# A change to a kernel

A Trainium2 kernel in Tile for eight cores. Each change is traced through the code before it is run; then its result is given, and at the end why.

## The inputs

From the reference program:

~~~python
D_MODEL = 1024
BATCH = 1
SEQ = 256
DEPTH = 1
N_MEM = 256
EPS = 1e-6
GLA_HEADS = 4
GLA_DK = D_MODEL // 16
GLA_DV = D_MODEL // 8
GLA_RANK = 16
GLA_GATE_NORMALIZER = 16.0
GLA_CHUNK = 64
MOBA_HEADS = 4
MOBA_DH = D_MODEL // 16
MOBA_BLOCK = 256
MOBA_TOPK = 3
MOBA_QBLOCK = 128
MEM_HEADS = 4
MEM_DH = D_MODEL // 16
GLA_QK_W = GLA_HEADS * GLA_DK
GLA_V_W = GLA_HEADS * GLA_DV
MOBA_W = MOBA_HEADS * MOBA_DH
MEM_W = MEM_HEADS * MEM_DH
D_MIX = GLA_V_W + MOBA_W + MEM_W
IN_SPLITS = (GLA_QK_W, GLA_QK_W, GLA_V_W, GLA_V_W, GLA_RANK, MOBA_W, MOBA_W, MOBA_W, MEM_W)
D_IN = sum(IN_SPLITS)
N_GROUPS = 4
EXPERTS_PER_GROUP = 8
N_EXPERTS = N_GROUPS * EXPERTS_PER_GROUP
MOE_TOPK = 2
MOE_FF = D_MODEL // 2
MOE_BLOCK = 128
kernel_name = 'hymba_gla_moba_mem_hmoe_layer'
_drawn_inputs = setup_float32
def setup_float32(seed: int = 0) -> dict:
    key = jax.random.key(0)
    ks = jax.random.split(key, 24)
    L = DEPTH
    def nrm(k, shape, fan_in):
        return jax.random.normal(k, shape, jnp.float32) * fan_in ** -0.5
    def gain(k, shape):
        return 1.0 + 0.02 * jax.random.normal(k, shape, jnp.float32)
    return {
        'x': jax.random.normal(ks[0], (BATCH, SEQ, D_MODEL), jnp.float32),
        'mem': jax.random.normal(ks[1], (BATCH, N_MEM, D_MODEL), jnp.float32),
        'attn_norm_g': gain(ks[2], (L, D_MODEL)),
        'mem_norm_g': gain(ks[3], (L, D_MODEL)),
        'w_in': nrm(ks[4], (L, D_MODEL, D_IN), D_MODEL),
        'w_gla_gk': nrm(ks[5], (L, GLA_RANK, GLA_QK_W), GLA_RANK),
        'b_gla_gk': 0.1 * jax.random.normal(ks[6], (L, GLA_QK_W), jnp.float32),
        'gla_out_norm_g': gain(ks[7], (L, GLA_DV)),
        'moba_q_norm_g': gain(ks[8], (L, MOBA_DH)),
        'moba_k_norm_g': gain(ks[9], (L, MOBA_DH)),
        'w_mem_kv': nrm(ks[10], (L, D_MODEL, 2 * MEM_W), D_MODEL),
        'mem_q_norm_g': gain(ks[11], (L, MEM_DH)),
        'mem_k_norm_g': gain(ks[12], (L, MEM_DH)),
        'w_out': nrm(ks[13], (L, D_MIX, D_MODEL), D_MIX),
        'ffn_norm_g': gain(ks[14], (L, D_MODEL)),
        'w_router_group': nrm(ks[15], (L, D_MODEL, N_GROUPS), D_MODEL),
        'b_router_group': 0.01 * jax.random.normal(ks[16], (L, N_GROUPS), jnp.float32),
        'w_router_expert': nrm(ks[17], (L, N_GROUPS, D_MODEL, EXPERTS_PER_GROUP), D_MODEL),
        'b_router_expert': 0.01 * jax.random.normal(ks[18], (L, N_GROUPS, EXPERTS_PER_GROUP), jnp.float32),
        'w_gate': nrm(ks[19], (L, N_EXPERTS, D_MODEL, MOE_FF), D_MODEL),
        'w_up': nrm(ks[20], (L, N_EXPERTS, D_MODEL, MOE_FF), D_MODEL),
        'w_down': nrm(ks[21], (L, N_EXPERTS, MOE_FF, D_MODEL), MOE_FF),
    }
def setup_float32(seed=0):
    import zlib
    import numpy as np
    out = dict(_drawn_inputs(seed))
    spreads = {}
    factors = {'mem_norm_g': 8.0,
     'gla_out_norm_g': 25.131,
     'moba_q_norm_g': 29.929,
     'moba_k_norm_g': 29.432,
     'mem_q_norm_g': 8.0,
     'mem_k_norm_g': 8.0,
     'b_router_group': 62.178,
     'b_router_expert': 25.006,
     'b_gla_gk': 2.903,
     'ffn_norm_g': 8.0}
    for name, (base, spread) in spreads.items():
        noise = np.random.default_rng([zlib.crc32(name.encode()), seed]).standard_normal(out[name].shape)
        drawn = base * np.exp(spread * noise) if base else spread * noise
        out[name] = jnp.asarray(drawn.astype(out[name].dtype))
    for name, factor in factors.items():
        out[name] = (out[name] * factor).astype(out[name].dtype)
    return out
def setup_inputs():
    return {k: jnp.asarray(v).astype(jnp.bfloat16) for k, v in setup_float32(0).items()}
~~~

## The kernel

This version passes the check below. Parts that the changes do not touch are left out, as marked.

~~~python
import numpy as np
import concourse.bass as bass
from concourse import mybir
F32 = mybir.dt.float32
BF = mybir.dt.bfloat16
U8 = mybir.dt.uint8
ALU = mybir.AluOpType
ACT = mybir.ActivationFunctionType
AX = mybir.AxisListType
EPS = 1e-6
NEG = -1.0e30
G8 = [list(range(8))]
CAP = 32
CAP = 32
ORDERED = {mybir.EngineType.PE, mybir.EngineType.Activation, mybir.EngineType.DVE, mybir.EngineType.Pool}
# ... lines 16 to 23 left out
def kernel(tc, ins, outs):
    nc = tc.nc
    V, S, P, T = nc.vector, nc.scalar, nc.gpsimd, nc.tensor
# ... lines 27 to 31 left out
    def behind(later, earlier):
        tc.add_manual_dep(later.ins, earlier.ins.name, NS, reason="order")
    with tc.sbuf_pool(name="sb", bufs=1) as sb, tc.psum_pool(name="pp", bufs=8) as pp:
        def ps(shape, dt=F32, name="ps"):
            return pp.tile(shape, dt, name=name, tag="bank")
        cur = [sb]
        def st(shape, dt, name):
            return cur[0].tile(shape, dt, name=name, tag=name)
        def flat(a):
            return a.rearrange("p a b -> p (a b)")
        pro = tc.manual_schedule(engines=ORDERED)
        pro.__enter__()
        x_sb = st([128, 2, 1024], BF, "x_sb")
        gst = st([8, 128], BF, "gst")
        S.dma_start(out=x_sb[:, 0], in_=ins["x"][0, 0:128])
        nc.sync.dma_start(out=x_sb[:, 1], in_=ins["x"][0, 128:256])
# ... lines 48 to 62 stand in the diff
        P.affine_select(out=trib[:], in_=onesb[:], pattern=[[1, 128]], compare_op=ALU.is_gt, fill=0.0, base=0, channel_multiplier=-1)
        iot = st([128, 32], F32, "iot")
        P.iota(iot[:], pattern=[[1, 32]], base=1000, channel_multiplier=0, allow_small_or_imprecise_dtypes=True)
        if CAP < 32:
            P.memset(iot[:, CAP:32], -5000.0)
        bmask = st([128, 4], F32, "bmask")
# ... lines 69 to 146 stand in the diff
        gh_b = st([128, 2, 64], BF, "gh_b")
        def late_small():
            for b in range(2):
                P.dma_start(out=gh_b[:, b], in_=ins["ffn_norm_g"][0].rearrange("(b r j) -> b r j", b=2, r=8)[b, bass.ds(pid, 1)].rearrange("o j -> (o j)").partition_broadcast(128))
            P.dma_start(out=brb[:, 0:4], in_=ins["b_router_group"][0].partition_broadcast(128))
            P.dma_start(out=brb[:, 4:36], in_=ins["b_router_expert"][0].rearrange("g e -> (g e)").partition_broadcast(128))
        def w_in(c0, n):
            return ins["w_in"][0, :, bass.ds(c0, n)].rearrange("(k p) c -> p k c", p=128)
        def proj_T(pt, W, nt, k):
            for i, a in enumerate((nt.hi, nt.lo)):
                T.matmul(pt, lhsT=W[:, k], rhs=a[k][:], start=(k == 0 and i == 0), stop=(k == 7 and i == 1))
        def proj_tok(pt, W, nt, t):
            for k in range(8):
                for i, a in enumerate((nt.hi, nt.lo)):
                    T.matmul(pt, lhsT=a[k][:, 128 * t:128 * t + 128], rhs=W[:, k], start=(k == 0 and i == 0), stop=(k == 7 and i == 1))
        class Router:
            def load(self):
                self.wrg = st([128, 8, 4], BF, "wrg")
                self.wre = st([128, 4, 64], BF, "wre")
                self.gf = st([128, 8], BF, "gf")
                P.dma_start(out=self.wrg[:], in_=ins["w_router_group"][0].rearrange("(p k) g -> p k g", k=8))
                P.dma_start(out=self.wre[:], in_=ins["w_router_expert"][0].rearrange("g (p k) e -> p g (k e)", k=8))
                P.dma_start(out=self.gf[:], in_=ins["ffn_norm_g"][0].rearrange("(p k) -> p k", k=8))
            def prep(self):
                self.wrh = st([128, 8, 36], BF, "wrh")
                self.wrl = st([128, 8, 36], BF, "wrl")
                wf = st([128, 8, 36], F32, "wf")
                gf = st([128, 8], F32, "gff")
                P.tensor_copy(gf[:], self.gf[:])
                P.tensor_tensor(wf[:, :, 0:4], self.wrg[:], gf[:].unsqueeze(2).to_broadcast([128, 8, 4]), ALU.mult)
                for g in range(4):
                    P.tensor_tensor(wf[:, :, 4 + 8 * g:12 + 8 * g], self.wre[:, g].rearrange("p (k e) -> p k e", k=8), gf[:].unsqueeze(2).to_broadcast([128, 8, 8]), ALU.mult)
                P.tensor_copy(self.wrh[:], wf[:])
                P.tensor_tensor(self.wrl[:], wf[:], self.wrh[:], ALU.subtract)
                self.own = [st([128, 36], BF, "wown%d" % i) for i in range(2)]
                for i, w in enumerate((self.wrh, self.wrl)):
                    P.tensor_copy(self.own[i][:], w[:, bass.ds(pid, 1), :].rearrange("p o c -> p (o c)"))
            def fold_pe(self, wor):
                wv8 = wor[:].rearrange("p (d k) -> p d k", k=8)
                for k in range(8):
                    T.transpose(self.wtp[:, k], wv8[:, :, k], identb[:])
            def fold_ev(self, evac):
                self.wt = st([128, 8, 128], BF, "wt")
                evac(self.wt[:], self.wtp[:])
            def combine(self, wcp):
                self.combine_pe(wcp)
                self.combine_ev(wcp)
            def combine_pe(self, wcp):
                for k in range(8):
                    for i, w in enumerate((self.wrh, self.wrl)):
                        T.matmul(wcp[:], lhsT=self.wt[:, k], rhs=w[:, k], start=(k == 0 and i == 0), stop=(k == 7 and i == 1))
            def combine_ev(self, wcp):
                self.wc = st([128, 36], F32, "wc")
                V.tensor_copy(self.wc[:], wcp[:])
            def logits(self, mx):
                lgp = ps([128, 2, 36], F32, "lgp")
                for t in range(2):
                    tt = slice(128 * t, 128 * t + 128)
                    for i in range(2):
                        T.matmul(lgp[:, t], lhsT=x8T[:, tt], rhs=self.own[i][:], start=i == 0, stop=False)
                    T.matmul(lgp[:, t], lhsT=mx[:, tt], rhs=self.wc[:], start=False, stop=True)
                V.tensor_copy(msgl[:], lgp[:])
        def out_proj(mb, wor):
            m5 = msg1[:].rearrange("p r (t b j) -> p r t b j", t=2, b=2)
            for t in range(2):
                for b in range(2):
                    po = ps([128, 512], F32, "po")
                    T.matmul(po[:], lhsT=mb[:, 128 * t:128 * t + 128], rhs=wor[:, 512 * b:512 * b + 512], start=True, stop=True)
                    (V.tensor_copy if b else S.copy)(m5[:, :, t, b], po[:].rearrange("p (r j) -> p r j", r=8))
        chain = [None]
        def after(d):
            if chain[0] is not None:
                tc.add_manual_dep(d.ins, chain[0].name, NS, reason="order")
            chain[0] = d.ins
# ... lines 221 to 225 left out
        def load(o, i):
            d = after(nc.sync.dma_start(out=o, in_=i))
            if len(bulk) >= 3:
                tc.add_manual_dep(d.ins, bulk[-3].ins.name, SY, reason="throttle")
            bulk.append(d)
        pieces = []
        for e in range(4):
            for b in range(2):
                for w, n in ((wg, "w_gate"), (wu, "w_up")):
                    pieces.append((w[64 * b:64 * b + 64, e], ins[n][0, e].rearrange("(b r j) f -> b j r f", b=2, r=8)[b]))
        for hh in range(2):
            for e in range(4):
                cs = slice(512 * hh, 512 * hh + 512)
                pieces.append((wd[:, e, :, cs], ins["w_down"][0, e, :, cs].rearrange("(k p) f -> p k f", p=128)))
# ... lines 240 to 246 stand in the diff
            wrr = st([128, 8, 128], BF, "wrr")
            wor = st([128, 1024], BF, "wor")
            wgk_b = st([16, 64], BF, "wgk_b")
            bgk_b = st([64, 1], BF, "bgk_b")
            gob = st([128, 1], BF, "gob")
            rt = Router()
            nc.sync.dma_start(out=wlr[:, :, 0:16], in_=ins["w_in"][0, :, 1536:1552].rearrange("(k p) c -> p k c", p=128))
# ... lines 254 to 265 stand in the diff
            P.memset(sgn[0:64], 1.0 / 16)
# ... lines 267 to 274 stand in the diff
            for t in range(2):
# ... lines 276 to 386 stand in the diff
            mem_sb = st([128, 2, 1024], BF, "mem_sb")
            gsm = st([8, 128], BF, "gsm")
            wq2 = st([128, 8, 128], BF, "wq2")
            wkv = st([128, 8, 128], BF, "wkv")
            wmm = st([128, 8, 128], BF, "wmm")
            wor = st([128, 1024], BF, "wor")
            rt = Router()
            for t in range(2):
                nc.sync.dma_start(out=mem_sb[:, t], in_=ins["mem"][0, 128 * t:128 * t + 128])
            nc.sync.dma_start(out=gsm[:], in_=ins["mem_norm_g"][0].rearrange("(k p) -> k p", k=8))
            for o, c0 in ((wq2[:, :, 0:64], 1552), (wq2[:, :, 64:128], 2320), (wkv[:, :, 0:64], 1808), (wkv[:, :, 64:128], 2064)):
                nc.sync.dma_start(out=o, in_=w_in(h * 64 + c0, 64))
            for i in range(2):
                nc.sync.dma_start(out=wmm[:, :, 64 - 64 * i:128 - 64 * i], in_=ins["w_mem_kv"][0, :, bass.ds(h * 64 + 256 * i, 64)].rearrange("(k p) c -> p k c", p=128))
# ... lines 401 to 421 stand in the diff
            P.tensor_tensor(gqk[:], gqf[:, 0:1], gqf[:, 1:2], ALU.mult)
# ... lines 423 to 462 stand in the diff
            s2 = [ps([128, 256], F32, "s2")]
            rt.wtp = ps([128, 8, 128], BF, "wtp")
            s2.append(ps([128, 256], F32, "s2"))
            vp = [ps([128, 2, 64], F32, "vp") for i in range(2)]
# ... lines 467 to 510 stand in the diff
                nms.append(st([128, 1], F32, "nm%d" % i))
                dens.append(st([128, 1], F32, "den%d" % i))
                prs.append(st([128, n], F32, "pr%d" % i))
            def soft_a(i):
                src, n, sc = segs[i]
                V.tensor_reduce(nms[i][:], src, AX.X, ALU.max, negate=True)
                if sc is None:
                    S.activation(prs[i][:], src, ACT.Exp, bias=nms[i][:, 0:1], accum_out=dens[i][:])
                else:
                    V.tensor_scalar(nms[i][:], nms[i][:], sc, None, ALU.mult)
                    S.activation(prs[i][:], src, ACT.Exp, bias=nms[i][:, 0:1], scale=sc, accum_out=dens[i][:])
            def soft_b(i):
                V.reciprocal(dens[i][:], dens[i][:])
                V.tensor_scalar(prs[i][:], prs[i][:], dens[i][:, 0:1], None, ALU.mult)
            vs = st([128, 2, 2, 64], F32, "vs")
            wcp = ps([128, 36], F32, "wcp")
            pts = [ps([128, 384 if i == 0 else 256], F32, "pt") for i in range(3)]
            pTs = [st([128, 384 if i == 0 else 256], F32, "pTs%d" % i) for i in range(3)]
            oT = ps([128, 256], F32, "oT")
            oT2 = ps([128, 256], F32, "oT2")
# ... lines 531 to 537 stand in the diff
            S.copy(vT[0:64], mkv[0:64])
            for t in range(2):
# ... lines 540 to 546 stand in the diff
            T.transpose(pts[0][:, 0:128], prs[0][:], ident[:])
            for j in range(2):
# ... lines 549 to 555 stand in the diff
                T.matmul(oT[0:64, 128:256], lhsT=vs[:, 0, j], rhs=pTs[0][:, 128 + 128 * j:256 + 128 * j], start=j == 0, stop=j == 1)
            soft_b(2)
            rt.combine_pe(wcp)
            soft_b(3)
            for i in range(2):
                for j in range(2):
                    T.transpose(pts[1 + i][:, 128 * j:128 * j + 128], prs[2 + i][:, 128 * j:128 * j + 128], ident[:])
            S.copy(pTs[1][:], pts[1][:])
            V.tensor_copy(pTs[2][:], pts[2][:])
            S.copy(mb[0:64], oT[0:64])
            for i in range(2):
                for j in range(2):
                    T.matmul(oT2[64:128, 128 * i:128 * i + 128], lhsT=vs[:, 1, j], rhs=pTs[1 + i][:, 128 * j:128 * j + 128], start=j == 0, stop=j == 1)
            V.tensor_copy(mx[0:64], oT[0:64])
            rt.combine_ev(wcp)
            S.copy(mb[64:128], oT2[64:128])
            V.tensor_copy(mx[64:128], oT2[64:128])
            out_proj(mb, wor)
            rt.logits(mx)
        cur[0] = sb
        chain[0] = cmp.cond_inst
        for o, i in pieces[3:]:
            load(o, i)
# ... lines 579 to 584 left out
        with tc.collective(replica_groups=G8, shared_outs=[alll[:]], sems=1, stream="l") as cc:
            (recv,) = cc.sems
            cc.remote_dma_broadcast_einops(alll[:], flat(msgl[:]), remote_sem=recv, repeat="R p f -> S p R f")
            cc.wait_inc(recv, 16, acquire=[alll[:]])
        xp = ps([128, 2, 128], F32, "xp")
        T.matmul(flat(xp[:]), lhsT=identb[:], rhs=xsh[:].rearrange("p t b j -> p (t b j)"), start=True, stop=False)
        for r in range(8):
            T.matmul(flat(xp[:]), lhsT=identb[:], rhs=all1[:, r], start=False, stop=r == 7)
# ... lines 593 to 595 left out
        V.tensor_tensor(msg2[:, 0:128].bitcast(BF).rearrange("p (t c) -> p t c", t=2), xp[:], gh_b[:].rearrange("p b j -> p (b j)").unsqueeze(1).to_broadcast([128, 2, 128]), ALU.mult)
# ... lines 597 to 710 left out
        def overflow(mc):
            acc = st([128, 8, 2, 2, 64], F32, "acc")
            V.memset(acc[:], 0.0)
            with tc.For_i(CAP, mc, CAP):
# ... lines 715 to 749 left out
                tr = ps([128, 256], BF, "tr")
# ... lines 751 to 799 left out
        cur[0] = sb
# ... lines 801 to 816 left out
~~~

## The check

Each version is built for the chip and then run in the instruction-level simulator with its race detector on. The run must end, and the outputs must be finite and agree with the reference within bounds. A version can fail by a data race, a semaphore race, a deadlock, NaN or inf, wrong values, a read of memory that it has not written, or a refusal by the build. The simulator fills memory that was never written with NaN and refuses most reads of bytes that still belong to an earlier tile. Tile gives a tile its slot at its first write; tiles of one tag take their slots in the order in which the code first writes them, while other ready work may be reordered; a deadlock over slots is found when the kernel is built. The race detector takes semaphore waits and drains, with what follows from them, as order. Queue order serves between TensorE's matmuls and transposes, except in the row-tile case below; on another engine it does not order a compute instruction's write after an earlier compute instruction's read, whatever the distance. It also counts as data races, when nothing orders them, two engines on one PSUM bank and 32-partition quadrant, reads included; two matmuls from different row tiles of one tiling mode into one bank and quadrant; and two Pool instructions in which different Q7 cores both read or both write the same 16 partitions, the cores being counted from each operand's start partition. A wait on an engine's compute instruction covers its earlier compute instructions. Most reads of SBUF or PSUM bytes last written under another tensor's name are refused, padding included.

## Change 1, to the kernel above

~~~diff
--- before.py
+++ after.py
@@ -48,15 +48,71 @@
         nc.sync.dma_start(out=gst[0:8], in_=ins["attn_norm_g"][0].rearrange("(k p) -> k p", k=8))
         dum = st([128, 512], BF, "dum")
         V.memset(dum[:], 0.0)
+        wlr = st([128, 8, 32], BF, "wlr")
+        V.memset(wlr[:], 0.0)
+        identb = st([128, 128], BF, "identb")
+        P.memset(identb[:], 0.0)
+        P.affine_select(out=identb[:], in_=identb[:], pattern=[[-1, 128]], compare_op=ALU.not_equal, fill=1.0, base=0, channel_multiplier=1)
         pid = nc.partition_id()
         S.preload_act_table_set("natural_log_exp_and_others")
-        wlr = st([128, 8, 32], BF, "wlr")
-        V.memset(wlr[:], 0.0)
         epst = st([128, 1], F32, "epst")
         P.memset(epst[:], EPS)
         ident = st([128, 128], F32, "ident")
         P.memset(ident[:], 0.0)
         P.affine_select(out=ident[:], in_=ident[:], pattern=[[-1, 128]], compare_op=ALU.not_equal, fill=1.0, base=0, channel_multiplier=1)
+        dps = ps([128, 512], F32, "dps")
+        def warm(n, o):
+            for _ in range(n):
+                T.matmul(o, lhsT=dum[:, 0:128], rhs=dum[:, 0:o.shape[1]], start=True, stop=True)
+        warm(3, dps[:])
+        def gains(src, name):
+            gp_ = ps([128, 8], BF, "gtp")
+            T.transpose(gp_[:], src[:], identb[0:8, 0:8])
+            g = st([128, 8], F32, name)
+            V.tensor_copy(g[:], gp_[:])
+            return g
+        def rsqrt(o, v, scale, name):
+            ln = st(list(v.shape), F32, name + "_ln")
+            S.activation(ln[:], v, ACT.Ln, bias=epst[0:v.shape[0], 0:1], scale=scale)
+            S.activation(o, ln[:], ACT.Exp, scale=-0.5)
+        junk = st([128, 1024], BF, "junk")
+        junk2 = st([128, 1024], BF, "junk2")
+        class NT:
+            def __init__(self, src, name):
+                self.src = src
+                self.hi = [st([128, 256], BF, name + "h%d" % k) for k in range(8)]
+                self.lo = [st([128, 256], BF, name + "l%d" % k) for k in range(8)]
+                self.tp = [ps([128, 2, 256], BF, "tp") for b in range(4)]
+            def ev(self, k):
+                g, tp = self.gT[:, k:k + 1], self.tp[k // 2][:, k % 2]
+                S.activation(self.hi[k][:], tp, ACT.Copy, scale=g)
+                V.scalar_tensor_tensor(self.lo[k][:], tp, g, self.hi[k][:], ALU.mult, ALU.subtract)
+            def tr(self, k, t):
+                T.transpose(self.tp[k // 2][:, k % 2, 128 * t:128 * t + 128], self.src[:, t, 128 * k:128 * k + 128], identb[:])
+        EVEN, ODD = (0, 2, 4, 6), (1, 3, 5, 7)
+        xsh = st([128, 2, 2, 64], BF, "xsh")
+        xs8 = st([128, 2, 128], BF, "xs8")
+        x8T = st([128, 256], BF, "x8T")
+        ssx = st([128, 3], F32, "ssx")
+        rsx = st([128, 2], F32, "rsx")
+        V.scalar_tensor_tensor(junk2[:], x_sb[:, 1], 1.0, x_sb[:, 1], ALU.mult, ALU.mult, accum_out=ssx[:, 1:2])
+        S.activation(junk[:, 0:512], x_sb[:, 0, 0:512], ACT.Square, accum_out=ssx[:, 0:1])
+        V.scalar_tensor_tensor(junk2[:, 512:1024], x_sb[:, 0, 512:1024], 1.0, x_sb[:, 0, 512:1024], ALU.mult, ALU.mult, accum_out=ssx[:, 2:3])
+        gtp = ps([128, 8], BF, "gtp")
+        nt = NT(x_sb, "x")
+        for k in range(8):
+            nt.tr(k, 1)
+        T.transpose(gtp[:], gst[:], identb[0:8, 0:8])
+        for k in EVEN + ODD:
+            nt.tr(k, 0)
+        nt.gT = st([128, 8], F32, "gx")
+        V.tensor_copy(nt.gT[:], gtp[:])
+        V.tensor_tensor(ssx[:, 0:1], ssx[:, 0:1], ssx[:, 2:3], ALU.add)
+        for k in EVEN:
+            nt.ev(k)
+        rsqrt(rsx[:], ssx[:, 0:2], 1.0 / 1024, "rsx")
+        for k in ODD:
+            nt.ev(k)
         onesb = st([128, 128], BF, "onesb")
         P.memset(onesb[:], 1.0)
         trib = st([128, 128], BF, "trib")
@@ -69,78 +125,11 @@
         P.memset(bmask[:], 1.0)
         P.affine_select(out=bmask[:], in_=bmask[:], pattern=[[-32, 4]], compare_op=ALU.is_ge, fill=0.0, base=0, channel_multiplier=1)
         P.affine_select(out=bmask[:], in_=bmask[:], pattern=[[32, 4]], compare_op=ALU.is_ge, fill=0.0, base=31, channel_multiplier=-1)
-        dps = ps([128, 512], F32, "dps")
-        def warm(n, o):
-            for _ in range(n):
-                T.matmul(o, lhsT=dum[:, 0:128], rhs=dum[:, 0:o.shape[1]], start=True, stop=True)
-        warm(8, dps[:])
-        def gains(src, name):
-            gp_ = ps([128, 8], BF, "gtp")
-            T.transpose(gp_[:], src[:], identb[0:8, 0:8])
-            g = st([128, 8], F32, name)
-            V.tensor_copy(g[:], gp_[:])
-            return g
-        def rsqrt(o, v, scale, name):
-            ln = st(list(v.shape), F32, name + "_ln")
-            S.activation(ln[:], v, ACT.Ln, bias=epst[0:v.shape[0], 0:1], scale=scale)
-            S.activation(o, ln[:], ACT.Exp, scale=-0.5)
-        junk = st([128, 1024], BF, "junk")
-        junk2 = st([128, 1024], BF, "junk2")
-        def stats(src, name):
-            ss = st([128, 2], F32, name + "ss")
-            S.activation(junk[:], src[:, 0], ACT.Square, accum_out=ss[:, 0:1])
-            V.scalar_tensor_tensor(junk2[:], src[:, 1], 1.0, src[:, 1], ALU.mult, ALU.mult, accum_out=ss[:, 1:2])
-            return ss
-        def diag(ss, name):
-            rs = st([128, 2], F32, name + "rs")
-            rsqrt(rs[:], ss[:], 1.0 / 1024, name)
-            dh = [st([128, 128], BF, name + "dh%d" % t) for t in range(2)]
-            dl = [st([128, 128], BF, name + "dl%d" % t) for t in range(2)]
-            for t in range(2):
-                if name == "m":
-                    S.activation(dh[t][:], identb[:], ACT.Copy, scale=rs[:, t:t + 1])
-                else:
-                    V.tensor_scalar(dh[t][:], identb[:], rs[:, t:t + 1], None, ALU.mult)
-                V.scalar_tensor_tensor(dl[t][:], ident[:], rs[:, t:t + 1], dh[t][:], ALU.mult, ALU.subtract)
-            return dh, dl
-        class NT:
-            def __init__(self, src, dd, gT, name):
-                self.src, self.dd, self.gT, self.tp = src, dd, gT, {}
-                self.hi = [st([128, 256], BF, name + "h%d" % k) for k in range(8)]
-                self.lo = [st([128, 256], BF, name + "l%d" % k) for k in range(8)]
-            def part(self, b):
-                self.tr(b)
-                for k in (2 * b, 2 * b + 1):
-                    self.ev(k)
-            def ev(self, k):
-                g, tp = self.gT[:, k:k + 1], self.tp[k // 2][:, k % 2]
-                S.activation(self.hi[k][:], tp, ACT.Copy, scale=g)
-                V.scalar_tensor_tensor(self.lo[k][:], tp, g, self.hi[k][:], ALU.mult, ALU.subtract)
-            def tr(self, b):
-                tp = self.tp[b] = ps([128, 2, 256], F32, "tp")
-                for kk in range(2):
-                    k = 2 * b + kk
-                    for t in range(2):
-                        for i in range(2):
-                            T.matmul(tp[:, kk, 128 * t:128 * t + 128], lhsT=self.src[:, t, 128 * k:128 * k + 128], rhs=self.dd[i][t][:], start=i == 0, stop=i == 1)
+        pro.__exit__(None, None, None)
         def x_copies():
             for t in range(2):
                 P.tensor_copy(xsh[:, t], x_sb[:, t].rearrange("p (b r j) -> p b r j", b=2, r=8)[:, :, bass.ds(pid, 1), :].rearrange("p b o j -> p b (o j)"))
                 P.tensor_copy(xs8[:, t], x_sb[:, t].rearrange("p (d k) -> p d k", k=8)[:, :, bass.ds(pid, 1)].rearrange("p d o -> p (d o)"))
-        def x_tr():
-            x8p = ps([128, 256], BF, "x8p")
-            for t in range(2):
-                T.transpose(x8p[:, 128 * t:128 * t + 128], xs8[:, t], identb[:])
-            S.copy(x8T[:], x8p[:])
-        xsh = st([128, 2, 2, 64], BF, "xsh")
-        xs8 = st([128, 2, 128], BF, "xs8")
-        x8T = st([128, 256], BF, "x8T")
-        ssx = stats(x_sb, "x")
-        identb = st([128, 128], BF, "identb")
-        V.tensor_copy(identb[:], ident[:])
-        gx = gains(gst, "gx")
-        ddx = diag(ssx, "x")
-        pro.__exit__(None, None, None)
         msg1 = st([128, 8, 256], BF, "msg1")
         msgl = st([128, 2, 36], F32, "msgl")
         brb = st([128, 36], BF, "brb")
@@ -240,7 +229,7 @@
         def early_bulk():
             for o, i in pieces[:3]:
                 nc.sync.dma_start(out=o, in_=i)
-        with tc.If(pid < 4) as cmp, tc.sbuf_pool(name="arm_a", bufs=1) as cur[0]:
+        with tc.If(pid < 4) as cmp, tc.sbuf_pool(name="arm_a", bufs=1) as cur[0], tc.manual_schedule(engines=ORDERED):
             h = pid % 4
             wqk = st([128, 8, 128], BF, "wqk")
             wv = st([128, 8, 128], BF, "wv")
@@ -254,12 +243,20 @@
             nc.sync.dma_start(out=wqk[:, :, 0:64], in_=w_in(h * 64, 64))
             nc.sync.dma_start(out=wqk[:, :, 64:128], in_=w_in(h * 64 + 256, 64))
             nc.sync.dma_start(out=wgk_b[:], in_=ins["w_gla_gk"][0, :, bass.ds(h * 64, 64)])
+            nc.sync.dma_start(out=bgk_b[:], in_=ins["b_gla_gk"][0, bass.ds(h * 64, 64)].unsqueeze(1))
             nc.sync.dma_start(out=wv[:], in_=w_in(h * 128 + 512, 128))
-            nc.sync.dma_start(out=bgk_b[:], in_=ins["b_gla_gk"][0, bass.ds(h * 64, 64)].unsqueeze(1))
+            nc.sync.dma_start(out=wrr[:], in_=w_in(h * 128 + 1024, 128))
             nc.sync.dma_start(out=wor[:], in_=ins["w_out"][0, bass.ds(h * 128, 128)])
-            nc.sync.dma_start(out=wrr[:], in_=w_in(h * 128 + 1024, 128))
             early_bulk()
-            rt.load()
+            onesf = st([128, 256], F32, "onesf")
+            P.memset(onesf[:], 1.0)
+            rep = st([16, 4, 32], BF, "rep")
+            P.tensor_copy(rep[:], identb[0:16, 0:32].unsqueeze(1).to_broadcast([16, 4, 32]))
+            rep2 = st([64, 2, 64], BF, "rep2")
+            P.tensor_copy(rep2[:], identb[0:64, 0:64].unsqueeze(1).to_broadcast([64, 2, 64]))
+            D = st([128, 2, 128], F32, "D")
+            for t in range(2):
+                P.tensor_scalar(D[:, t], ident[:], rsx[:, t:t + 1], None, ALU.mult)
             P.dma_start(out=gob[:], in_=ins["gla_out_norm_g"][0].unsqueeze(1))
             sgn = st([128, 1], F32, "sgn")
             lnq = st([128, 1], F32, "lnq")
@@ -267,8 +264,6 @@
             P.memset(sgn[64:128], -1.0 / 16)
             P.memset(lnq[0:64], float(np.log(0.125)))
             P.memset(lnq[64:128], 0.0)
-            onesf = st([128, 256], F32, "onesf")
-            P.memset(onesf[:], 1.0)
             maskf = st([128, 128], F32, "maskf")
             P.affine_select(out=maskf[:], in_=onesf[:, 0:128], pattern=[[1, 128]], compare_op=ALU.is_ge, fill=0.0, base=0, channel_multiplier=-1)
             mask = st([128, 2, 128], U8, "mask")
@@ -276,111 +271,119 @@
                 P.tensor_copy(mask[:, t], maskf[:])
             am = st([128, 2, 128], F32, "am")
             P.memset(am[:], 0.0)
-            rep = st([16, 4, 32], BF, "rep")
-            P.tensor_copy(rep[:], identb[0:16, 0:32].unsqueeze(1).to_broadcast([16, 4, 32]))
-            rep2 = st([64, 2, 64], BF, "rep2")
-            P.tensor_copy(rep2[:], identb[0:64, 0:64].unsqueeze(1).to_broadcast([64, 2, 64]))
-            bgk = st([128, 1], F32, "bgk")
+            rt.load()
+            x_copies()
             gobf = st([128, 1], F32, "gobf")
-            x_copies()
             P.tensor_copy(gobf[:], gob[:])
             rt.prep()
             late_small()
-            nt = NT(x_sb, ddx, gx, "x")
-            for b in range(4):
-                nt.part(b)
-            x_tr()
+            qkp = ps([128, 256], F32, "qkp")
+            lrp = ps([128, 256], F32, "lrp")
+            rsbp = ps([128, 256], F32, "rsbp")
             gkp = ps([128, 3, 64], F32, "gkp")
+            zp = ps([128, 256], F32, "zp")
+            vp = [ps([128, 128], F32, "vp") for t in range(2)]
+            rp = ps([128, 256], F32, "rp")
+            def lr(ks):
+                for i, a in enumerate((nt.hi, nt.lo)):
+                    for g, k in enumerate(ks):
+                        T.matmul(lrp[32 * g:32 * g + 32], lhsT=wlr[:, k], rhs=a[k][:], start=(ks == EVEN and i == 0), stop=(ks == ODD and i == 1), tile_position=(0, 32 * g))
+            lr(EVEN)
+            for k in EVEN:
+                proj_T(qkp[:], wqk, nt, k)
+            T.matmul(rsbp[:], lhsT=onesf[:, 0:128], rhs=flat(D[:]), start=True, stop=True)
             T.matmul(gkp[:, 0:2], lhsT=rep[:].rearrange("p a b -> p (a b)"), rhs=wgk_b[:].unsqueeze(1).to_broadcast([16, 2, 64]), start=True, stop=True)
             T.matmul(gkp[:, 2, 0:1], lhsT=rep2[:].rearrange("p a b -> p (a b)"), rhs=bgk_b[:], start=True, stop=True)
+            rsb = st([128, 256], F32, "rsb")
+            S.copy(rsb[:], rsbp[:])
+            lr(ODD)
             wgk = st([128, 128], F32, "wgk")
+            bgk = st([128, 1], F32, "bgk")
             V.tensor_copy(wgk[:], gkp[:, 0:2].rearrange("p a b -> p (a b)"))
             V.tensor_copy(bgk[:], gkp[:, 2, 0:1])
-            lrp = ps([128, 256], F32, "lrp")
-            qkp = ps([128, 256], F32, "qkp")
-            def lr(k0):
-                for i, a in enumerate((nt.hi, nt.lo)):
-                    for g in range(4):
-                        T.matmul(lrp[32 * g:32 * g + 32], lhsT=wlr[:, k0 + g], rhs=a[k0 + g][:], start=(k0 == 0 and i == 0), stop=(k0 == 4 and i == 1), tile_position=(0, 32 * g))
-            for k in range(4):
+            lrT = st([128, 256], F32, "lrT")
+            V.tensor_tensor(lrT[:], lrp[:], rsb[:], ALU.mult)
+            for k in (1, 3):
                 proj_T(qkp[:], wqk, nt, k)
-            lr(0)
-            for k in range(4, 7):
+            T.matmul(zp[:], lhsT=wgk[:], rhs=lrT[:], start=True, stop=True)
+            for k in (5, 7):
                 proj_T(qkp[:], wqk, nt, k)
-            lr(4)
-            proj_T(qkp[:], wqk, nt, 7)
-            rt.wtp = ps([128, 8, 128], BF, "wtp")
-            rt.fold_pe(wor)
-            rt.fold_ev(S.copy)
-            lrT = st([128, 256], F32, "lrT")
-            V.tensor_copy(lrT[:], lrp[:])
-            vp = ps([128, 2, 128], F32, "vp")
-            proj_tok(vp[:, 0], wv, nt, 0)
-            zp = ps([128, 256], F32, "zp")
-            T.matmul(zp[:], lhsT=wgk[:], rhs=lrT[:], start=True, stop=True)
             za = st([128, 256], F32, "za")
             zm = st([128, 256], F32, "zm")
+            ze = st([128, 256], F32, "ze")
             S.activation(za[:], zp[:], ACT.Abs, bias=bgk[:, 0:1])
             V.tensor_scalar(zm[:], zp[:], bgk[:, 0:1], 0.0, ALU.add, ALU.min)
-            ze = st([128, 256], F32, "ze")
             S.activation(ze[:], za[:], ACT.Exp, scale=-1.0)
-            lnz = S.activation(ze[:], ze[:], ACT.Ln, bias=1.0)
+            S.activation(ze[:], ze[:], ACT.Ln, bias=1.0)
+            qks = st([128, 2, 128], F32, "qks")
+            V.tensor_tensor(flat(qks[:]), qkp[:], rsb[:], ALU.mult)
+            for k in range(8):
+                proj_T(rp[:], wrr, nt, k)
+            for t in range(2):
+                proj_tok(vp[t][:], wv, nt, t)
             cum = st([128, 2, 128], F32, "cum")
             V.tensor_tensor_scan(flat(cum[:]), zm[:], ze[:], 0.0, ALU.add, ALU.subtract)
-            proj_tok(vp[:, 1], wv, nt, 1)
-            rp = ps([128, 256], F32, "rp")
-            for k in range(8):
-                proj_T(rp[:], wrr, nt, k)
             cb = st([128, 2], F32, "cb")
             V.tensor_scalar(cb[:], cum[:, :, 63], sgn[:, 0:1], -1.0, ALU.mult, ALU.mult)
             V.tensor_scalar(cb[:], cb[:], lnq[:, 0:1], None, ALU.add)
+            fx = st([64, 1], F32, "fx")
+            V.tensor_tensor(fx[:], cum[0:64, 1, 63:64], cum[0:64, 0, 63:64], ALU.subtract)
+            rps = st([128, 256], F32, "rps")
+            V.tensor_tensor(rps[:], rp[:], rsb[:], ALU.mult)
             e12 = st([128, 2, 128], F32, "e12")
             for t in range(2):
                 S.activation(e12[:, t], cum[:, t], ACT.Exp, scale=sgn[:, 0:1], bias=cb[:, t:t + 1])
             ki = st([64, 2, 128], F32, "ki")
             qd = st([64, 2, 128], F32, "qd")
-            V.tensor_tensor(flat(ki[:]), qkp[64:128], flat(e12[64:128]), ALU.mult)
-            V.tensor_tensor(flat(qd[:]), qkp[0:64], flat(e12[0:64]), ALU.mult)
-            fx = st([64, 1], F32, "fx")
-            V.tensor_tensor(fx[:], cum[0:64, 1, 63:64], cum[0:64, 0, 63:64], ALU.subtract)
+            V.tensor_tensor(flat(ki[:]), flat(qks[64:128]), flat(e12[64:128]), ALU.mult)
+            V.tensor_tensor(flat(qd[:]), flat(qks[0:64]), flat(e12[0:64]), ALU.mult)
             S.activation(fx[:], fx[:], ACT.Exp, scale=1.0 / 16)
             v = st([128, 2, 128], F32, "v")
-            behind(S.copy(v[:], vp[:]), lnz)
+            for t in range(2):
+                S.activation(v[:, t], vp[t][:], ACT.Copy, scale=rsx[:, t:t + 1])
             sg = st([128, 256], F32, "sg")
-            behind(S.activation(sg[:], rp[:], ACT.Exp, scale=-1.0), lnz)
-            S.activation(sg[:], sg[:], ACT.Ln, bias=1.0)
-            S.activation(sg[:], sg[:], ACT.Exp, scale=-1.0)
+            x8p = ps([128, 256], BF, "x8p")
+            for t in range(2):
+                T.transpose(x8p[:, 128 * t:128 * t + 128], xs8[:, t], identb[:])
+            rt.wtp = ps([128, 8, 128], BF, "wtp")
+            rt.fold_pe(wor)
             ktp = ps([128, 64], F32, "ktp")
+            apm = ps([128, 2, 128], F32, "apm")
+            sp = ps([64, 128], F32, "sp")
+            op = ps([128, 256], F32, "op")
+            wcp = ps([128, 36], F32, "wcp")
+            osp = ps([128, 256], F32, "osp")
             T.transpose(ktp[:], ki[:, 0], ident[0:64, 0:64])
-            apm = ps([128, 2, 128], F32, "apm")
             for t in range(2):
                 T.matmul(apm[:, t], lhsT=ki[:, t], rhs=qd[:, t], start=True, stop=True)
             kt = st([128, 64], F32, "kt")
             S.copy(kt[:], ktp[:])
+            S.activation(sg[:], rps[:], ACT.Exp, scale=-1.0)
             V.copy_predicated(am[:], mask[:], apm[:])
-            sp = ps([64, 128], F32, "sp")
             T.matmul(sp[:], lhsT=kt[:], rhs=v[:, 0], start=True, stop=True)
             sst = st([64, 128], F32, "sst")
             S.activation(sst[:], sp[:], ACT.Copy, scale=fx[:, 0:1])
-            op = ps([128, 256], F32, "op")
+            S.activation(sg[:], sg[:], ACT.Ln, bias=1.0)
+            S.activation(sg[:], sg[:], ACT.Exp, scale=-1.0)
             T.matmul(op[:, 0:128], lhsT=v[:, 0], rhs=am[:, 0], start=True, stop=True)
             T.matmul(op[:, 128:256], lhsT=v[:, 1], rhs=am[:, 1], start=True, stop=False)
             T.matmul(op[:, 128:256], lhsT=sst[:], rhs=qd[:, 1], start=False, stop=True)
-            V.scalar_tensor_tensor(sg[:], rp[:], gobf[:, 0:1], sg[:], ALU.mult, ALU.mult)
-            rt.combine(ps([128, 36], F32, "wcp"))
+            V.scalar_tensor_tensor(sg[:], rps[:], gobf[:, 0:1], sg[:], ALU.mult, ALU.mult)
             sqo = st([128, 256], F32, "sqo")
             S.activation(sqo[:], op[:], ACT.Square)
-            osp = ps([128, 256], F32, "osp")
             T.matmul(osp[:], lhsT=onesf[:, 0:128], rhs=sqo[:], start=True, stop=True)
             osg = st([128, 256], F32, "osg")
             V.tensor_tensor(osg[:], op[:], sg[:], ALU.mult)
             ors = st([128, 256], F32, "ors")
             rsqrt(ors[:], osp[:], 1.0 / 128, "ors")
+            S.copy(x8T[:], x8p[:])
+            rt.fold_ev(S.copy)
             mx = st([128, 256], F32, "mx")
             mb = st([128, 256], BF, "mb")
             V.tensor_tensor(mb[:], osg[:], ors[:], ALU.mult)
             P.tensor_tensor(mx[:], osg[:], ors[:], ALU.mult)
             out_proj(mb, wor)
+            rt.combine(wcp)
             rt.logits(mx)
         with cmp.Else(), tc.sbuf_pool(name="arm_b", bufs=1) as cur[0], tc.manual_schedule(engines=ORDERED):
             h = pid % 4
@@ -401,21 +404,31 @@
             for i in range(2):
                 nc.sync.dma_start(out=wor[64 * i:64 * i + 64], in_=ins["w_out"][0, bass.ds(h * 64 + 512 + 256 * i, 64)])
             early_bulk()
-            x_copies()
+            bd = st([128, 128], F32, "bd")
+            P.memset(bd[:], 0.0)
+            P.memset(bd[0:64, 0:64], 1.0)
+            P.memset(bd[64:128, 64:128], 1.0)
+            onec = st([128, 64], F32, "onec")
+            P.memset(onec[:], 1.0)
+            sm = st([128, 384], F32, "sm")
+            dist = sm[:, 0:256]
+            P.iota(dist, pattern=[[-1, 256]], base=128, channel_multiplier=1, allow_small_or_imprecise_dtypes=True)
             gq4 = st([128, 2], BF, "gq4")
             for j, pair in enumerate((("moba_q_norm_g", "mem_q_norm_g"), ("moba_k_norm_g", "mem_k_norm_g"))):
                 for i, n in enumerate(pair):
                     P.dma_start(out=gq4[64 * i:64 * i + 64, j:j + 1], in_=ins[n][0].unsqueeze(1))
             slope = st([128, 1], F32, "slope")
             P.dma_start(out=slope[:], in_=slope_tab[bass.ds(h, 1)].rearrange("a p c -> p (a c)"))
-            rt.load()
-            sm = st([128, 384], F32, "sm")
-            dist = sm[:, 0:256]
-            P.iota(dist, pattern=[[-1, 256]], base=128, channel_multiplier=1, allow_small_or_imprecise_dtypes=True)
-            bd = st([128, 128], F32, "bd")
-            P.memset(bd[:], 0.0)
-            P.memset(bd[0:64, 0:64], 1.0)
-            P.memset(bd[64:128, 64:128], 1.0)
+            epx = st([128, 2], F32, "epx")
+            epm = st([128, 2], F32, "epm")
+            rsm = st([128, 2], F32, "rsm")
+            mss = st([128, 3], F32, "mss")
+            V.tensor_scalar(epx[:], ssx[:, 0:2], EPS / 1024, EPS * EPS, ALU.mult, ALU.add)
+            Dx = st([128, 2, 128], F32, "Dx")
+            Dm = st([128, 2, 128], F32, "Dm")
+            for t in range(2):
+                P.tensor_scalar(Dx[:, t], ident[:], epx[:, t:t + 1], 64.0, ALU.mult, ALU.mult)
+            x_copies()
             gqf = st([128, 2], F32, "gqf")
             gqk = st([128, 1], F32, "gqk")
             P.tensor_copy(gqf[:], gq4[:])
@@ -423,40 +436,15 @@
             P.tensor_scalar(gqk[:], gqk[:], 0.125, None, ALU.mult)
             bias = st([128, 384], F32, "bias")
             P.tensor_scalar(dist, dist, slope[:, 0:1], -1.0, ALU.mult, ALU.mult)
-            P.affine_select(out=bias[:, 128:384], in_=dist, pattern=[[-1, 256]], compare_op=ALU.is_ge, fill=NEG, base=128, channel_multiplier=1)
-            P.tensor_copy(bias[:, 0:128], bias[:, 256:384])
-            rt.prep()
-            late_small()
             qT = st([128, 256], F32, "qT")
             kT = st([128, 256], F32, "kT")
             mkT = st([128, 256], F32, "mkT")
             vT = st([128, 256], F32, "vT")
-            nt = NT(x_sb, ddx, gx, "x")
-            mss = st([128, 3], F32, "mss")
-            S.activation(junk[:], mem_sb[:, 0], ACT.Square, accum_out=mss[:, 0:1])
-            S.activation(junk[:, 0:512], mem_sb[:, 1, 0:512], ACT.Square, accum_out=mss[:, 1:2])
-            V.scalar_tensor_tensor(junk2[:, 0:512], mem_sb[:, 1, 512:1024], 1.0, mem_sb[:, 1, 512:1024], ALU.mult, ALU.mult, accum_out=mss[:, 2:3])
-            V.tensor_tensor(mss[:, 1:2], mss[:, 1:2], mss[:, 2:3], ALU.add)
-            for b in range(4):
-                nt.tr(b)
-            for k in (0, 2):
-                nt.ev(k)
             q2 = ps([128, 256], F32, "q2")
             kv = ps([128, 256], F32, "kv")
-            proj_T(q2[:], wq2, nt, 0)
-            gm_ = gains(gsm, "gm_")
-            nm = NT(mem_sb, diag(mss[:, 0:2], "m"), gm_, "m")
-            for k in (4, 6, 1, 3, 5, 7):
-                nt.ev(k)
+            gtm = ps([128, 8], BF, "gtm")
             nrp = ps([128, 260], F32, "nrp")
-            proj_T(kv[:], wkv, nt, 0)
-            for k in (2, 4, 6):
-                proj_T(q2[:], wq2, nt, k)
-                proj_T(kv[:], wkv, nt, k)
-            for b in range(4):
-                nm.tr(b)
-                proj_T(q2[:], wq2, nt, 2 * b + 1)
-                proj_T(kv[:], wkv, nt, 2 * b + 1)
+            nm = NT(mem_sb, "m")
             mkv = ps([128, 256], F32, "mkv")
             s1 = ps([128, 384], F32, "s1")
             x8p = ps([128, 256], BF, "x8p")
@@ -467,44 +455,71 @@
             sqq = st([128, 256], F32, "sqq")
             ksq = st([128, 256], F32, "ksq")
             rq = st([128, 2, 2], F32, "rq")
-            nm.ev(0)
-            nm.ev(2)
-            nm.ev(4)
+            S.activation(junk[:], mem_sb[:, 0], ACT.Square, accum_out=mss[:, 0:1])
+            V.scalar_tensor_tensor(junk2[:, 0:512], mem_sb[:, 1, 512:1024], 1.0, mem_sb[:, 1, 512:1024], ALU.mult, ALU.mult, accum_out=mss[:, 2:3])
+            for k in EVEN:
+                proj_T(q2[:], wq2, nt, k)
+            T.transpose(gtm[:], gsm[:], identb[0:8, 0:8])
+            nm.gT = st([128, 8], F32, "gm_")
+            V.tensor_copy(nm.gT[:], gtm[:])
+            for k in EVEN:
+                for t in range(2):
+                    nm.tr(k, t)
+                    nm.tr(k + 1, t)
+            for k in EVEN:
+                proj_T(kv[:], wkv, nt, k)
+            for k in ODD:
+                proj_T(kv[:], wkv, nt, k)
+            for k in ODD:
+                proj_T(q2[:], wq2, nt, k)
+            T.matmul(nrp[0:64, 0:256], lhsT=onec[:], rhs=flat(Dx[:]), start=True, stop=False)
+            for k in EVEN:
+                nm.ev(k)
+            S.activation(ksq[0:64], kv[0:64], ACT.Square)
+            S.activation(junk[:, 0:512], mem_sb[:, 1, 0:512], ACT.Square, accum_out=mss[:, 1:2])
+            V.tensor_tensor(mss[:, 1:2], mss[:, 1:2], mss[:, 2:3], ALU.add)
+            V.tensor_scalar(epm[:], mss[:, 0:2], EPS / 1024, EPS * EPS, ALU.mult, ALU.add)
+            for t in range(2):
+                P.tensor_scalar(Dm[:, t], ident[:], epm[:, t:t + 1], 64.0, ALU.mult, ALU.mult)
+            P.affine_select(out=bias[:, 128:384], in_=dist, pattern=[[-1, 256]], compare_op=ALU.is_ge, fill=NEG, base=128, channel_multiplier=1)
+            P.tensor_copy(bias[:, 0:128], bias[:, 256:384])
+            rt.load()
+            rt.prep()
+            late_small()
+            T.matmul(nrp[0:64, 0:256], lhsT=bd[0:64, 0:64], rhs=ksq[0:64], start=False, stop=True)
+            for k in EVEN:
+                proj_T(mkv[:], wmm, nm, k)
+            nm.ev(1)
+            nm.ev(3)
+            S.activation(ksq[0:64], nrp[0:64, 0:256], ACT.Ln, scale=1.0 / 64)
+            S.activation(ksq[0:64], ksq[0:64], ACT.Exp, scale=-0.5)
+            V.tensor_scalar(qT[:], q2[:], gqk[:, 0:1], None, ALU.mult)
+            nm.ev(5)
+            nm.ev(7)
             S.activation(sqq[:], q2[:], ACT.Square)
-            V.tensor_scalar(qT[:], q2[:], gqk[:, 0:1], None, ALU.mult)
-            nm.ev(6)
-            S.activation(ksq[0:64], kv[0:64], ACT.Square)
+            V.tensor_tensor(kT[0:64], kv[0:64], ksq[0:64], ALU.mult)
+            for t in range(2):
+                T.matmul(nrp[:, 256 + 2 * t:258 + 2 * t], lhsT=sqq[:, 128 * t:128 * t + 128], rhs=bd[:].rearrange("p (a b) -> p a b", b=64)[:, :, 0], start=True, stop=True)
+            for k in ODD:
+                proj_T(mkv[:], wmm, nm, k)
+            T.matmul(nrp[64:128, 0:256], lhsT=onec[:], rhs=flat(Dm[:]), start=True, stop=False, tile_position=(0, 64))
+            for t in range(2):
+                S.activation(rq[:, t], nrp[:, 256 + 2 * t:258 + 2 * t], ACT.Ln, bias=epx[:, t:t + 1], scale=1.0 / 64)
+            S.activation(flat(rq[:]), flat(rq[:]), ACT.Exp, scale=-0.5)
             S.copy(vT[64:128], kv[64:128])
-            nm.ev(1)
-            for k in (0, 2):
-                proj_T(mkv[:], wmm, nm, k)
-            for t in range(2):
-                T.matmul(nrp[:, 256 + 2 * t:258 + 2 * t], lhsT=sqq[:, 128 * t:128 * t + 128], rhs=bd[:].rearrange("p (a b) -> p a b", b=64)[:, :, 0], start=True, stop=True)
-            T.matmul(nrp[0:64, 0:256], lhsT=bd[0:64, 0:64], rhs=ksq[0:64], start=True, stop=True)
-            for k in (4, 6):
-                proj_T(mkv[:], wmm, nm, k)
-            rt.fold_pe(wor)
-            nm.ev(3)
-            S.activation(ksq[0:64], nrp[0:64, 0:256], ACT.Ln, bias=epst[0:64, 0:1], scale=1.0 / 64)
-            S.activation(ksq[0:64], ksq[0:64], ACT.Exp, scale=-0.5)
-            rsqrt(rq[:].rearrange("p a b -> p (a b)"), nrp[:, 256:260], 1.0 / 64, "rq")
-            nm.ev(5)
-            V.tensor_tensor(kT[0:64], kv[0:64], ksq[0:64], ALU.mult)
-            nm.ev(7)
-            rt.fold_ev(S.copy)
             T.matmul(s1[:, 0:128], lhsT=qT[0:64, 0:128], rhs=kT[0:64, 0:128], start=True, stop=True)
             T.matmul(s1[:, 128:384], lhsT=qT[0:64, 128:256], rhs=kT[0:64, 0:256], start=True, stop=True)
-            for k in (1, 3, 5, 7):
-                proj_T(mkv[:], wmm, nm, k)
+            S.activation(ksq[64:128], mkv[64:128], ACT.Square)
+            rsqrt(rsm[:], mss[:, 0:2], 1.0 / 1024, "rsm")
+            T.matmul(nrp[64:128, 0:256], lhsT=bd[64:128, 64:128], rhs=ksq[64:128], start=False, stop=True)
             V.scalar_tensor_tensor(sm[:, 0:128], s1[:, 0:128], rq[:, 0, 0:1], bias[:, 0:128], ALU.mult, ALU.add)
             V.scalar_tensor_tensor(sm[:, 128:384], s1[:, 128:384], rq[:, 1, 0:1], bias[:, 128:384], ALU.mult, ALU.add)
-            S.activation(ksq[64:128], mkv[64:128], ACT.Square)
             for t in range(2):
                 T.transpose(x8p[:, 128 * t:128 * t + 128], xs8[:, t], identb[:])
             for t in range(2):
                 T.transpose(vp[0][:, t], vT[64:128, 128 * t:128 * t + 128], ident[64:128, 64:128])
-            T.matmul(nrp[64:128, 0:256], lhsT=bd[64:128, 64:128], rhs=ksq[64:128], start=True, stop=True)
-            warm(3, vp[1][:].rearrange("p a b -> p (a b)"))
+            rt.fold_pe(wor)
+            warm(2, vp[1][:].rearrange("p a b -> p (a b)"))
             segs = [(sm[:, 0:128], 128, None), (sm[:, 128:384], 256, None), (s2[0][:], 256, rq[:, 0, 1:2]), (s2[1][:], 256, rq[:, 1, 1:2])]
             prs, nms, dens = [], [], []
             for i, (src, n, sc) in enumerate(segs):
@@ -531,7 +546,7 @@
             mb = st([128, 256], BF, "mb")
             mx = st([128, 256], F32, "mx")
             soft_a(0)
-            S.activation(ksq[64:128], nrp[64:128, 0:256], ACT.Ln, bias=epst[64:128, 0:1], scale=1.0 / 64)
+            S.activation(ksq[64:128], nrp[64:128, 0:256], ACT.Ln, scale=1.0 / 64)
             S.activation(ksq[64:128], ksq[64:128], ACT.Exp, scale=-0.5)
             soft_a(1)
             V.tensor_tensor(mkT[64:128], mkv[64:128], ksq[64:128], ALU.mult)
@@ -540,7 +555,9 @@
                 T.matmul(s2[t][:], lhsT=qT[64:128, 128 * t:128 * t + 128], rhs=mkT[64:128, 0:256], start=True, stop=True)
             for t in range(2):
                 T.transpose(vp[1][:, t], vT[0:64, 128 * t:128 * t + 128], ident[0:64, 0:64])
-            S.copy(vs[:, 0], vp[0][:])
+            for t in range(2):
+                S.activation(vs[:, 0, t], vp[0][:, t], ACT.Copy, scale=rsx[:, t:t + 1])
+            rt.fold_ev(S.copy)
             S.copy(x8T[:], x8p[:])
             soft_b(0)
             soft_b(1)
@@ -549,7 +566,8 @@
                 T.transpose(pts[0][:, 128 + 128 * j:256 + 128 * j], prs[1][:, 128 * j:128 * j + 128], ident[:])
             soft_a(2)
             soft_a(3)
-            S.copy(vs[:, 1], vp[1][:])
+            for t in range(2):
+                S.activation(vs[:, 1, t], vp[1][:, t], ACT.Copy, scale=rsm[:, t:t + 1])
             S.copy(pTs[0][:], pts[0][:])
             T.matmul(oT[0:64, 0:128], lhsT=vs[:, 0, 0], rhs=pTs[0][:, 0:128], start=True, stop=True)
             for j in range(2):
~~~

### Trace

**Step 1. Inventory, in diff order.**
- Prologue: `wlr` and `identb` move up; `identb` is now built on Pool. `warm` drops from 8 to 3. `NT` now transposes raw x into four BF tiles `tp` (tag "bank"). `gtp`, `ssx` [128,3], `rsx` and `nt` live in `sb`.
- Removed: `stats`, `diag`, `x_tr`, the `ident`-to-`identb` copy and `ddx`.
- Arm A: `manual_schedule(ORDERED)` is added. New are `D`, `rsbp`, `rsb`, `qks`, `rps`, a two-tile `vp`, and `lr(EVEN)`/`lr(ODD)`. Both `behind` edges go.
- Arm B, front: `onec`, `epx`, `epm`, `rsm`, `Dx`, `Dm`, `gtm`; Pool work is reordered.
- Arm B, middle: `nrp` gets seed matmuls, and two Ln calls lose the `epst` bias.
- Arm B, end: `vs` is scaled by `rsx`/`rsm`, and `rt.fold_ev` moves.

**Step 2. Prologue operands and order.** `nt.tr(k, t)` writes `self.tp[k // 2][:, k % 2, 128 * t:...]`. For k=0,t=1 that is tp0 bytes 256–511; for k=3,t=1, tp1 bytes 768–1023; for k=7,t=0, tp3 bytes 512–767. Each run is 128 BF elements, even and 4-byte aligned, which is the form the Trainium skill says puts every transposed element at its own address. All 16 blocks are written before any `ev`. `gT` is set before the first `ev` reads it. Each scalar is a [128,1] F32 operand, and `scalar_tensor_tensor` has a single PSUM tensor input.

ScalarE's Ln in `rsqrt(rsx...)` needs VectorE's `ssx` add, which stands ahead of the four even `lo` writes. VectorE's `lo[k]` needs ScalarE's `hi[k]`, issued earlier. Neither queue waits on something behind its own head.

**Step 3. ScalarE and VectorE in one `tp` bank.** Could `hi[1]` and `lo[0]` read tp0 together? They are two engines on one bank of one tile, and Tile orders such pairs in code order: `lo[0]` comes from the EVEN loop, `hi[1]` from the ODD loop. All prologue readers come before the arms, so these slots are released without help from them.

**Step 4. Arm A PSUM slots (8).** First writes on TensorE: lrp, qkp, rsbp, gkp, zp, rp, vp0, vp1 make eight. Then x8p, wtp, ktp, apm, sp, op, osp, four po, wcp, lgp. Does x8p, the ninth, wait on something behind it? lrp frees at `lrT`, rsbp at `S.copy(rsb[:]...)`, gkp at `wgk`/`bgk`, zp at `za`/`zm`; all need only earlier TensorE work. rp frees at `rps`, and vp at the `v` copies, which precede `kt` on ScalarE. Even with nothing of the second set freed, x8p to osp are seven. The po tiles follow `mb`, after ktp, apm, sp, op and osp have been read. No cycle exists.

**Step 5. Arm A queues under the new fixed order.** ScalarE: rsb, za, ze twice, e12, fx, v, kt, sg, sst, sg twice, sqo, ors, x8T, wt. VectorE: wgk, bgk, lrT, zm, qks, cum, cb, fx, rps, ki, qd, am, sg, osg. The tightest loop is `op` → `sst` → `sp` → `kt` → `ktp` → `ki` → `e12`, each earlier in its own queue. VectorE's `sg` product needs ScalarE's last `sg` Exp, which waits only on `sst` before it. The removed `behind` edges held ScalarE copies after Ln; the fixed order now places them there.

**Step 6. Arm A arithmetic.** `D[:, t]` is the identity times `rsx[:, t]`; the all-ones matmul gives rs[token] on every row. lrp, qkp and rp (tokens along columns) are multiplied by `rsb`; vp (tokens on partitions) by `rsx[:, t]`. `lr(EVEN)` starts each quadrant once (g=0..3 take k=0,2,4,6), and `lr(ODD)` adds k=1,3,5,7 with no start. The qkp order 0,2,4,6,1,3,5,7 starts at 0 and stops at 7. The two SBUF inputs of `ki` both start at partition 64, and those of `qd` at 0.

**Step 7. Arm B slots.** First writes: q2, gtm, tp0–tp3, kv, nrp are eight; mkv is ninth. gtm is freed by `V.tensor_copy(nm.gT[:], gtm[:])`, needing only the transpose, so mkv gets a slot. By s1, q2 and all `nm.tp` have their last readers issued ahead of it. At vp1 the live set is nrp, mkv, s1, x8p, vp0, wtp, vp1: seven. s1 is read before s2 is needed, nrp and mkv before s2[1]. pts0 is then seventh (x8p, vp0, wtp, vp1, two s2), and oT eighth even if nothing were freed.

**Step 8. The `nrp` bank.** Does a start destroy an open sum? In order: `onec` with `Dx` on partitions 0–63, start; `bd[0:64]` adds and stops; ScalarE reads it; the two `nrp[:, 256+2t...]` groups start and stop; `onec` with `Dm` starts on 64–127; ScalarE reads columns 256–259; `bd[64:128]` adds and stops. No start falls inside either open pair. A start clears bits, not data, by the Trainium skill's PSUM page, so columns 256–259 stay readable after the `Dm` start.

The `bd` matmuls use 64-row tiles at rows 0 and 64, but write quadrants 0–1 and 2–3 respectively. The `onec` ones use all 128 rows, a different tiling mode. `tile_position=(0, 64)` agrees with operand row 0 and output partition 64.

**Step 9. Epsilon algebra.** Raw q needs mean(q²)+eps/rs², and 1/rs² is ss/1024+eps. `epx = ssx*EPS/1024+EPS*EPS` is exactly that product. The seed is 64·epx per token and Ln scales by 1/64, so k matches without a bias; `rq` takes `epx` as per-partition bias. `epm` uses `mss[:, 0:2]` after its add. V rows get rsx for x tokens and rsm for memory tokens, as the transposed layout requires.

**Step 10. Arm B queue cycle.** Pool's `Dm` waits on VectorE `epm`, which waits on ScalarE's half-row Square, issued after the even `ev` and the kv Square. That Square needs kv only; TensorE reached kv without `Dm`. `Dx` precedes `Dm` on Pool. VectorE's `sm` writes need `bias`, so they follow Pool's last use of `dist`, which shares `sm`.

**Step 11. Pool partitions and space.** `identb` is written and read from partition 0, so the same cores serve it. The three `bd` memsets overlap in bytes from starts 0 and 64; Tile tracks that write-after-write, and their sequence is unchanged. `nt` (8 KiB) moves from both arms to `sb`, leaving `sb` plus arm nearly level; the total cannot be formed, since lines are left out. Those lines also hide any other use of the removed helpers.

**Step 12. Forecast.** No fault was reached. The riskiest new access is the seeded accumulation in `nrp[64:128, 0:256]`, held open across ScalarE's read of the same bank. It is closed by `T.matmul(nrp[64:128, 0:256], lhsT=bd[64:128, 64:128], ..., start=False, stop=True)`, with no start between it and its seed. The version is expected to pass; residual risk lies in the hidden lines and total space.

Verdict before the run: it passes the check (chance of passing: 82 in 100).

### Result

The version passed the check.

## Why change 1 passed

A near version read memory that it had not written, or went out of bounds:

~~~text
concourse.bass_interp.WorkerFailure: Worker process crashed during simulation: 5 (exit code 1), 6 (exit code 1), 7 (exit code 1), 8 (exit code 1)
Worker 5 raised RuntimeError: Attempt to read data for sbuf tensor epm_564 (id: 114) accessed memory that's uninitialized
(The other workers' errors are in this exception's `raised`, and on stderr.)
~~~

From that version to this one:

~~~diff
--- before.py
+++ after.py
@@ -437,11 +437,4 @@
             bias = st([128, 384], F32, "bias")
             P.tensor_scalar(dist, dist, slope[:, 0:1], -1.0, ALU.mult, ALU.mult)
-            for t in range(2):
-                P.tensor_scalar(Dm[:, t], ident[:], epm[:, t:t + 1], 64.0, ALU.mult, ALU.mult)
-            P.affine_select(out=bias[:, 128:384], in_=dist, pattern=[[-1, 256]], compare_op=ALU.is_ge, fill=NEG, base=128, channel_multiplier=1)
-            P.tensor_copy(bias[:, 0:128], bias[:, 256:384])
-            rt.load()
-            rt.prep()
-            late_small()
             qT = st([128, 256], F32, "qT")
             kT = st([128, 256], F32, "kT")
@@ -487,4 +480,11 @@
             V.tensor_tensor(mss[:, 1:2], mss[:, 1:2], mss[:, 2:3], ALU.add)
             V.tensor_scalar(epm[:], mss[:, 0:2], EPS / 1024, EPS * EPS, ALU.mult, ALU.add)
+            for t in range(2):
+                P.tensor_scalar(Dm[:, t], ident[:], epm[:, t:t + 1], 64.0, ALU.mult, ALU.mult)
+            P.affine_select(out=bias[:, 128:384], in_=dist, pattern=[[-1, 256]], compare_op=ALU.is_ge, fill=NEG, base=128, channel_multiplier=1)
+            P.tensor_copy(bias[:, 0:128], bias[:, 256:384])
+            rt.load()
+            rt.prep()
+            late_small()
             T.matmul(nrp[0:64, 0:256], lhsT=bd[0:64, 0:64], rhs=ksq[0:64], start=False, stop=True)
             for k in EVEN:
~~~

The easiest place to break was the first read of `epm`. The memory-side seed `Dm` is built on Pool from `epm[:, t:t + 1]`, and `epm` exists only once both memory sums are in `mss`.

The code writes `V.tensor_scalar(epm[:], mss[:, 0:2], EPS / 1024, EPS * EPS, ALU.mult, ALU.add)` first and the `Dm` loop after it. Tile derives read-after-write edges from each tile's access history as instructions are traced, so the Pool reads wait for that VectorE write.

The near version had the same two `P.tensor_scalar(Dm[:, t], ...)` lines just after the slope multiply on `dist`, ahead of the `epm` write. A read traced first has no writer to wait for; the later write can only be ordered behind it. The message says `epm_564` was read "uninitialized". It names the tile but not the reader; the `Dm` line is that reader, as the only read of `epm` in the second arm, which is printed whole, and the only line on `epm` that moved. `affine_select`, `rt.load()`, `rt.prep()` and `late_small()` moved too, keeping their Pool order after `Dm`.

`Dx` could stay early because `epx` is written directly above it from prologue sums. The seed matmul on `Dm` follows the new place.

On a chip. No chip run of this version is shown, and a pass in the simulator leaves that open.

The trace in hindsight. The forecast was right. Step 10 comes nearest: it has `Dm` wait on `epm`, which presumes the printed order, but it tests only for a queue cycle and never asks whether the write stands first. Step 12 names the `nrp` sum as riskiest instead.

Step 1 is false: "`gtp` ... live in `sb`"; `gtp = ps([128, 8], BF, "gtp")` is a PSUM tile of tag "bank". Step 5 is false: the removed edges "held ScalarE copies after Ln"; they held one copy (`v`) and one Exp activation (`sg`).

The slot counts of steps 4 and 7 recount correctly. Step 11's space remark and its doubt about hidden uses of removed helpers rested on left-out lines; the pass settles both for the build and simulator.

To carry over. When a small operand's producer moves later in a reordered Tile kernel, check that every reader of it stands after the writing line, since Tile derives read-after-write edges from the writes already traced.
